# A change to a kernel

A Trainium2 kernel in raw Bass. Each change is traced through the code before it is run; then its result is given, and at the end why.

## The inputs

From the reference program:

~~~python
D_MODEL = 2048
BATCH = 1
SEQ = 256
DEPTH = 1
HEAD_DIM = 128
D_MIX = D_MODEL
POOL_WIDTH = D_MIX // 4
N_POOL_GROUPS = 4
POOL_GROUP_DIM = POOL_WIDTH // N_POOL_GROUPS
POOL_WINDOWS = (2, 4, 8, 16)
ATTN_WIDTH = D_MIX // 2
N_ATTN_HEADS = ATTN_WIDTH // HEAD_DIM
LRU_WIDTH = D_MIX - POOL_WIDTH - ATTN_WIDTH
N_LRU_BLOCKS = 4
LRU_BLOCK_DIM = LRU_WIDTH // N_LRU_BLOCKS
LRU_CONV_WIDTH = 4
LRU_C = 8.0
D_FF = ((8 * D_MODEL // 3 + 255) // 256) * 256
FFN_CONV_WIDTH = 3
Q_BLOCK = 128
N_IN = POOL_WIDTH + 3 * ATTN_WIDTH + N_ATTN_HEADS + 2 * LRU_WIDTH
EPS = 1e-6
DEPTH_2 = 2
CHUNK = 64
N_MEM = 256
N_BRANCH = 4
BRANCH_WIDTH = D_MODEL // 4
N_HEADS = BRANCH_WIDTH // HEAD_DIM
IDX_HEADS = 8
IDX_DIM = 64
TOPK_MAX = 256
ROPE_BASE = 10000.0
W = BRANCH_WIDTH
SPLIT_SIZES = (W, W, W, W, IDX_HEADS * IDX_DIM, IDX_DIM, IDX_HEADS,
               W, W, W, W,
               W, W, W, W,
               W, W,
               N_BRANCH * D_MODEL)
def setup_inputs(seed=0):
    out = dict(first_inputs(seed))
    for name, value in second_inputs(seed + 1).items():
        if name != "x":
            out[name + "_2"] = value
    return out
def setup_inputs(seed=0):
    import zlib
    import numpy as np
    out = dict(_drawn_inputs(seed))
    spreads = {}
    factors = {'lru_conv_b': 4.928,
     'lru_ba': 23.192,
     'lru_bi': 8.0,
     'ffn_conv_b': 7.256,
     'qk_norm_g_2': 8.0,
     'ret_norm_g_2': 5.935,
     'hgrn_norm_g_2': 5.833}
    for name, (base, spread) in spreads.items():
        noise = np.random.default_rng([zlib.crc32(name.encode()), seed]).standard_normal(out[name].shape)
        drawn = base * np.exp(spread * noise) if base else spread * noise
        out[name] = jnp.asarray(drawn.astype(out[name].dtype))
    for name, factor in factors.items():
        out[name] = (out[name] * factor).astype(out[name].dtype)
    return out
~~~

## The kernel

This version passes the check below. Parts that the changes do not touch are left out, as marked.

~~~python
import itertools
from contextlib import ExitStack
import numpy as np
import concourse.bass as bass
from concourse import mybir
F32 = mybir.dt.float32
F32R = mybir.dt.float32r
ALU = mybir.AluOpType
ACT = mybir.ActivationFunctionType
AX = mybir.AxisListType
P = 128
S = 256
TB = S // P
D = 2048
KD = D // P
NW = 512
NB = D // NW
KC = 2
GT = KD // KC
RING = 4
HD = 128
NH = 4
# ... lines 23 to 26 left out
X_HOME = 19
X_FROM, X_TO, X_LEFT = 14, 32, 56
RAW_DEEP, RAW_DEEP_TO = RING + 1, 80
LAYERS = 2
# ... lines 31 to 33 left out
IDX_DIM = 64
# ... lines 35 to 44 left out
SCALE = float(HD) ** -0.5
FRONT = ("mk0", "mk1", "mv0", "y", "p", "q0", "x", "k0", "v0", "q1", "k1", "v1", "o0", "o1", "o2", "o3", "mv1",
# ... lines 47 to 77 left out
def ada_slots(n):
    if n < X_FROM:
        first = (14, 16, 4, 6)[n % 4]
    elif n < X_TO:
        first = (X_HOME, X_HOME + 2, 4, 6, 14, 16)[(n - X_FROM) % 6]
    elif n < X_LEFT:
        first = (X_HOME, X_HOME + 2, 14, 16)[(n - X_TO) % 4]
# ... lines 85 to 100 left out
        self.kind, self.branch, self.n, self.first, self.tiles = kind, branch, n, first, tiles
        self.acts, self.dves = acts, dves
        self.end = first + tiles
SECTIONS = ((4, 0, 1, 2, 3), (0, 1, 2, 3), (0, 2, 1, 3), (0, 1))
def layer_uses():
    uses, at, acts, dves = [], 0, 0, 0
# ... lines 107 to 112 left out
    for kind, branch, n, tiles in order:
        if kind in ("col", "gate"):
            acts += 1
        else:
            dves += 1
        uses.append(Use(kind, branch, n, at, tiles, acts, dves))
        at += tiles
    assert at == LTILES
# ... lines 121 to 128 stand in the diff
TAKES = {use.end - 1 + RING + (3 if use.first == 0 else 0): use for use in USES if use.kind in ("col", "gate")}
GATE_ACTS = {(use.branch, use.n): use.acts for use in USES if use.kind == "gate"}
T_A, T_B, T_C, T_M, T_OUT = (next(use.first for use in USES if use.branch == b) for b in range(5))
T_Y = [next(use.first for use in USES if use.kind == "branch" and use.branch == b) for b in range(4)]
VEC = {}
_at = 0
for _name, _n in (("g_mix", KD), ("g_ffn", KD), ("final_g", KD), ("pool_scale", 4),
                  ("conv_w", 16), ("conv_b", 4), ("ba", 4), ("bi", 4), ("lam", 4),
                  ("ffn_w", 3 * FF // P), ("ffn_b", FF // P), ("lb", LAYERS * NH),
                  ("mk_g", LAYERS), ("b_ada", ADA // P)):
# ... lines 139 to 158 left out
def seen_block(sb_, tb):
    return slice((sb_ + tb) * P, (sb_ + tb + 1) * P)
SEEN = [(0, 0), (0, 1), (1, 1)]
class Steps:
    def __init__(self, eng, sem):
        self.eng, self.sem, self.base, self.count, self.outer = eng, sem, 0, 0, []
    def __call__(self, ins):
        ins.then_inc(self.sem, 1)
        self.count += 1
    def settle(self):
        self.eng.wait_ge(self.sem, self.base + self.count)
# ... lines 170 to 177 left out
def build(nc, t):
    with ExitStack() as ctx:
        def sb(name, shape, dt=F32):
            return ctx.enter_context(nc.sbuf_tensor(name, shape, dt))
        def sem(name):
            return ctx.enter_context(nc.semaphore(name))
        x = sb("x_rows", [P, TB, D])
        hT_hi = sb("hT_hi", [P, KD, S], F32R)
        hT_lo = sb("hT_lo", [P, KD, S], F32R)
# ... lines 187 to 204 left out
        pg = [ctx.enter_context(nc.psum_tensor(f"pg{b}", [P, TB, NW], F32)) for b in range(2)]
        pm_all = ctx.enter_context(nc.psum_tensor("pm", [P, 4, NW], F32))
        pm = [pm_all[:, b, :] for b in range(4)]
        def view(kb, *dims):
            n = int(np.prod(dims))
            assert int(kb * 256) + n <= 19456
            v = R[:, int(kb * 256):int(kb * 256) + n]
            names = "abcd"[:len(dims)]
            if len(dims) == 1:
                return v
            return v.rearrange(f"p ({' '.join(names)}) -> p {' '.join(names)}",
                               **{k: d for k, d in zip(names[1:], dims[1:])})
# ... lines 217 to 231 left out
        ident, ones = C("ident"), C("ones")
# ... lines 233 to 320 left out
        g_cv = view(32, 4, S)
        a_f = view(36, 4, S)
# ... lines 323 to 326 left out
        junk = view(36, TB, D)
        U = view(0, 5, TB, NW)
        QK2 = view(20, 2, NH, S)
        PT2 = view(20, NH, TB, S)
        qiT = view(20, 4, S)
        kiT = view(24, S)
        score = view(28, TB, S)
        ki2 = view(30, TB, P)
        small_u = view(31, TB, SMALL)
# ... lines 336 to 341 stand in the diff
        yT_lo = view_r(72, 4, S)
        mT_hi = view_r(0, KD, S)
        mT_lo = view_r(16, KD, S)
        rows_b = view(28, 2, TB, NW)
        rope_t = view(16, TB, NW)
        PT_b = view(28, NH, TB, S)
        T = [view(0, NH, S), view(16, NH, S), view(20, NH, S), view(24, NH, S)]
        spans = (view(10, NH * S // 4), view(8, NH * S // 2))
        A_c = view(28, NH, TB, S)
        sq_c = view(0, NH * S)
        PT_m = view(24, NH, TB, S)
# ... lines 353 to 365 left out
        vec_in, con_in, late_in, cons1_in, mem1_in, band_in, fw_in, lw_in = map(
            sem, ("vec_in", "con_in", "late_in", "cons1_in", "mem1_in", "band_in", "fw_in", "lw_in"))
        x_in = [sem(f"x_in{tb}") for tb in range(TB)]
        mem_in = [sem(f"mem_in{i}") for i in range(4)]
        ada_in = {i: sem(f"ada_in{i}") for i in sorted({load[0] for n in range(len(BLOCKS)) for load in ada_loads(n)})}
        raw_in = [sem(f"raw_in{i}") for i in range(RING)]
        ffn_ada_in = {i: sem(f"ffn_ada_in{i}") for i in range(14, 19)}
        front_in = [sem(f"front_in{i}") for i in range(RAW_DEEP)]
        out_stored, out_half, last_ready = map(sem, ("out_stored", "out_half", "last_ready"))
        hi_done, lo_done, tile_used = map(sem, ("hi_done", "lo_done", "tile_used"))
        evac_act, evac_dve = map(sem, ("evac_act", "evac_dve"))
        dve_step, act_step = map(sem, ("dve_step", "act_step"))
        section = sem("section")
        waited = sem("waited")
        c_hi_done, c_lo_done, c_hi_used, warm_in = map(sem, ("c_hi_done", "c_lo_done", "c_hi_used", "warm_in"))
        c_in, c_ps, c_ready, ada_used, gate_T, mod_taken, mod2_ready = map(
            sem, ("c_in", "c_ps", "c_ready", "ada_used", "gate_T", "mod_taken", "mod2_ready"))
        hT_hi_done, hm_ready, xr_ready = map(sem, ("hT_hi_done", "hm_ready", "xr_ready"))
        ssq_done, var_done, std_done = map(sem, ("ssq_done", "var_done", "std_done"))
# ... lines 385 to 391 stand in the diff
            sem, ("silu_done", "y_ready", "y_T_ps", "y_T_sb", "y_split"))
        gate_sb, gate_out, gate_in, F_split = map(sem, ("gate_sb", "gate_out", "gate_in", "F_split"))
        lam_in, lam_out = map(sem, ("lam_in", "lam_out"))
        zf_ps, zf_in, zf_out, F_ready, F_ps, F_sb, wf_hi_done, wf_ready = map(
            sem, ("zf_ps", "zf_in", "zf_out", "F_ready", "F_ps", "F_sb", "wf_hi_done", "wf_ready"))
        pool_ps, pool_sb = map(sem, ("pool_ps", "pool_sb"))
        lru_ps, lru_act, lru_dve = map(sem, ("lru_ps", "lru_act", "lru_dve"))
        ff_ps, ff_tap, ff_conv, ff_silu, aT_ready = map(
            sem, ("ff_ps", "ff_tap", "ff_conv", "ff_silu", "aT_ready"))
        small_ps, small_sb, idx_ps, idx_sb, rel_ps, rel_sb, rel_used = map(
            sem, ("small_ps", "small_sb", "idx_ps", "idx_sb", "rel_ps", "rel_sb", "rel_used"))
        rope_done, ret_ps, ret_sb = map(sem, ("rope_done", "ret_ps", "ret_sb"))
        K_ready, K_packed, A_ps, A_sb = map(sem, ("K_ready", "K_packed", "A_ps", "A_sb"))
        merged_ready, mT_ps, mT_hi_done, mT_ready = map(
            sem, ("merged_ready", "mT_ps", "mT_hi_done", "mT_ready"))
        xb_ready, xT_ps, xT_hi_done, hk_ready, rs_ready, fg_in, x_normed = map(
            sem, ("xb_ready", "xT_ps", "xT_hi_done", "hk_ready", "rs_ready", "fg_in", "x_normed"))
        sw_hi_done, sw_ready, smallT_sb = map(sem, ("sw_hi_done", "sw_ready", "smallT_sb"))
# ... lines 410 to 442 left out
        def front_bank(u, tb=slice(None)):
            b = BANK[FRONT[u]]
            return pg[b][:, tb, :] if b < 2 else pm_all[:, (2, 0)[b - 2]:(4, 2)[b - 2], :][:, tb, :]
        AT0, AT = 2, 2
        @block.sync
        def _(sp):
# ... lines 449 to 454 left out
            for g in range(FT):
# ... lines 456 to 462 left out
                for n in CHUNK_TURNS.get(g, ()):
# ... lines 464 to 467 left out
                    for at, first, last in ada_loads(n):
                        sp.dma_start(half_slots(at, (last - first) // AH).rearrange("p a d -> p (a d)"),
                                     t["w_ada"][n][:, first:last]).then_inc(ada_in[at], 16)
# ... lines 471 to 486 left out
            def tiles(group, count=GT):
# ... lines 488 to 494 left out
            for n in range(NB - 1):
                sp.wait_ge(xb_ready, LAYERS * NB + n + 1)
# ... lines 497 to 503 left out
        def _(pool):
            pool.wait_ge(hT_ready, P_MIX + GT)
            pool.dma_start(band, t["band"]).then_inc(band_in, 16)
            def gate(h, dest):
# ... lines 508 to 510 left out
                pool.dma_start(dest, gates[h].partition_broadcast(P)).then_inc(gate_in, 16)
# ... lines 512 to 514 left out
            for n in range(BY_SP, len(BLOCKS)):
                pool.wait_ge(ada_used, ada_before(n) + 1)
                for at, first, last in ada_loads(n):
                    pool.dma_start(half_slots(at, (last - first) // AH).rearrange("p a d -> p (a d)"),
                                   t["w_ada"][n][:, first:last]).then_inc(ffn_ada_in[at], 16)
# ... lines 520 to 531 left out
        def _(act):
            def split(group, tiles, first=False):
                for g in tiles:
# ... lines 535 to 537 left out
                    act.activation(w_hi[:, g % RING, :, :].rearrange("p c n -> p (c n)"), raw[:, g % RING, :],
                                   ACT.Copy).then_inc(hi_done, 1)
            def take(group, b, dest, func=ACT.Copy):
                act.wait_ge(tile_used, (group + 1) * GT)
                act.activation(dest, flat(pg[b][:, :, :]), func).then_inc(evac_act, 1)
# ... lines 543 to 548 left out
            def row_std(occ):
                act.wait_ge(var_done, occ + 1)
                act.activation(rstd, ssq, ACT.Sqrt).then_inc(std_done, 1)
            def head_std(occ, n):
                act.wait_ge(hss_done, occ + 1)
                act.activation(hrs[:, 0:n], hss[:, 0:n], ACT.Sqrt).then_inc(hstd_done, 1)
            def y_transposed(occ, dest, gain=None):
                for q in range(2):
                    act.wait_ge(y_T_ps, occ * 2 + q + 1)
                    for c in range(2):
                        k = 2 * q + c
                        i = act.activation(dest[:, k, :], pm[2 + q][:, c * S:(c + 1) * S], ACT.Copy,
                                           scale=1.0 if gain is None else gain[:, k:k + 1])
                    i.then_inc(y_T_sb, 1)
            def gain_of_turned(value, dest, gain, done):
                act.wait_ge(turned_rows, value)
                for k in range(NH):
                    i = act.activation(dest[:, k, :], dest[:, k, :], ACT.Copy, scale=gain[:, k:k + 1])
                    if k % 2:
                        i.then_inc(done, 1)
            def heads_T(value, banks, dest, scale=1.0):
                for i, b in enumerate(banks):
                    act.wait_ge(T_ps, value + i + 1)
                    act.activation(flat(dest[:, 2 * i:2 * i + 2, :]), pm[b][:, :], ACT.Copy,
                                   scale=scale).then_inc(T_sb, 1)
# ... lines 574 to 612 left out
            def upto(t):
                nonlocal fed
                while fed < t:
                    g = fed
                    act.wait_ge(front_in[RAW_PLACE[g]] if g < FT else raw_in[g % RING], 16 * (RAW_TURN[g] if g < FT else 1))
                    if g >= RING:
                        act.wait_ge(tile_used, g - RING + 1)
                    act.activation(w_hi[:, g % RING, :, :].rearrange("p c n -> p (c n)"), raw_at(g),
                                   ACT.Copy).then_inc(hi_done, 1)
                    u = front_takes.get(g)
                    if u is not None:
                        act.wait_ge(tile_used, F_END[u])
                        name = FRONT[u]
                        if name == "x":
                            for b in range(4):
                                i = act.activation(X_[:, b, :], front_bank(u)[:, b // 2, b % 2 * S:(b % 2 + 1) * S],
                                                   ACT.Identity, bias=V("conv_b")[:, b:b + 1],
                                                   scale=V("conv_w")[:, 4 * b + 3:4 * b + 4])
                            i.then_inc(evac_act, 1)
                        else:
                            act.activation(flat(front_dest[name]), flat(front_bank(u)), ACT.Copy,
                                           scale=SCALE if name in ("q0", "q1") else 1.0).then_inc(evac_act, 1)
                    for l in range(LAYERS):
                        tb = g - F_END[FRONT.index(f"mk{l}")] - RING
                        if 0 <= tb < TB:
                            mem_head_squares(l, tb)
                    refill_at(g)
                    fed += 1
            def modulated(p, rows, first):
                n = first + 4 * p
                for c in range(2):
                    k = 2 * p + c
                    act.activation(hT_hi[:, k, :], rows[:, k, :], ACT.Identity, bias=mod[:, n + 2 + c:n + 3 + c],
                                   scale=mod[:, n + c:n + c + 1])
                for c in range(2):
                    k = 2 * p + c
                    i = act.activation(rows[:, k, :], rows[:, k, :], ACT.Identity, bias=mod[:, n + 2 + c:n + 3 + c],
                                       scale=mod[:, n + c:n + c + 1])
# ... lines 651 to 656 left out
            def turned_rows_T(q, first):
                act.wait_ge(rowsT_ps, GT + q + 1)
                src = pm[q % 2].rearrange("p (c s) -> p c s", c=KC)
# ... lines 660 to 766 left out
            act.activation(flat(wf_hi), flat(w_f), ACT.Copy).then_inc(wf_hi_done, 1)
# ... lines 768 to 781 left out
            for q in range(2):
                act.wait_ge(pool_ps, q + 1)
                act.activation(flat(pool_d[:, 2 * q:2 * q + 2, :]), pm[2 + q][:, :],
                               ACT.Copy).then_inc(pool_sb, 1)
# ... lines 786 to 794 left out
            for q in range(2):
                act.wait_ge(pool_ps, q + 3)
                for c in range(2):
                    g = 2 * q + c
                    for tb in range(TB):
                        i = act.activation(ordered(y_pool, tb)[:, g, :],
                                           turned(pm[2 + q].rearrange("p (c s) -> p c s", c=2), tb)[:, c, :], ACT.Copy,
                                           scale=V("pool_scale")[:, g:g + 1])
# ... lines 803 to 817 left out
            act.activation(flat(F_t), pm[2][:, 0:TB * 8], ACT.Copy, scale=-1.0).then_inc(F_sb, 1)
# ... lines 819 to 822 left out
            act.activation(flat(GR), flat(GR), ACT.Identity, bias=1.0, scale=0.044715).then_inc(lru_act, 1)
# ... lines 824 to 827 left out
            act.activation(flat(GR), flat(GR), ACT.Tanh, scale=0.7978845608028654).then_inc(lru_act, 1)
# ... lines 829 to 899 left out
            gate_row(1)
            split(g0 + 2, range(4, 6))
            tap(NFF - 1)
            split(g0 + 2, range(6, 8))
            silu(NFF - 1)
# ... lines 905 to 916 stand in the diff
                for tb in range(TB):
                    act.activation(junk[:, tb, 0:NW], x[:, tb, n * NW:(n + 1) * NW], ACT.Square,
                                   accum_out=ssq_n[:, tb * NB + n:tb * NB + n + 1]).then_inc(ssq_done, 1)
            def root(occ):
                act.wait_ge(var_done, occ + 1)
                act.activation(rstd, ssq, ACT.Sqrt).then_inc(std_done, 1)
            entry(0, 0)
            for l in range(LAYERS):
# ... lines 925 to 930 left out
                turn0 = l * TURNS
                fed = RING if l else 1
                def take_use(use):
                    act.wait_ge(tile_used, tile0 + use.end)
                    src = pg[(l * len(USES) + USES.index(use)) % 2]
                    if use.kind == "col":
                        if use.branch and use.n == 0:
                            act.wait_ge(section, end + END_A + use.branch - 1)
                        dest, func = U[:, SECTIONS[use.branch][use.n], :, :], ACT.Copy
                    else:
# ... lines 941 to 944 left out
                        dest, func = sg[:, use.n, :, :], ACT.Sigmoid
# ... lines 946 to 948 left out
                def upto(t):
                    nonlocal fed
                    while fed < t:
                        if l < LAYERS - 1 or fed < LTILES:
                            split((tile0 + fed) // GT, (fed % GT,))
                        use = TAKES.get(fed)
                        fed += 1
                        if use is not None:
                            take_use(use)
                def attn_at(t, occ, S_, PT, seen):
                    def exp(h):
                        act.wait_ge(max_done, occ * NH + h + 1)
                        for tb in range(TB):
                            row = S_[:, h, tb, 0:keys_seen(tb) if seen else S]
                            i = act.activation(row, row, ACT.Exp,
                                               bias=nmax[:, 2 * h + tb:2 * h + tb + 1],
# ... lines 965 to 971 stand in the diff
                    exp(0)
                    upto(t + 1)
                    exp(1)
                    upto(t + 2)
                    exp(2)
# ... lines 977 to 992 left out
                act.activation(flat(sw_hi), small_w[:, :], ACT.Copy).then_inc(sw_hi_done, 1)
# ... lines 994 to 1011 left out
                act.activation(smallT[0:SMALL, :], pm[0][0:SMALL, 0:S], ACT.Copy).then_inc(smallT_sb, 1)
# ... lines 1013 to 1015 left out
                for tb in range(TB):
                    i = act.activation(small_u[:, tb, :], pm[1][:, tb * SMALL:(tb + 1) * SMALL], ACT.Copy,
                                       scale=rs[:, tb:tb + 1])
                i.then_inc(small_sb, 1)
                upto(T_A + 20)
                for i in range(2):
                    act.wait_ge(idx_ps, l * 3 + i + 1)
                    act.activation(flat(qiT[:, 2 * i:2 * i + 2, :]), pm[i][:, :], ACT.Copy).then_inc(idx_sb, 1)
                act.wait_ge(idx_ps, l * 3 + 3)
                act.activation(kiT, pm[2][:, 0:S], ACT.Copy).then_inc(idx_sb, 1)
                for h in range(IDX_HEADS):
                    upto(T_A + 22 + h // 2 + (h >= 4))
                    act.wait_ge(rel_ps, l * IDX_HEADS + h + 1)
                    act.activation(flat(rel[:, h, :, :])[:, P:], pm[h % 4][:, P:], ACT.Relu,
                                   scale=float(IDX_DIM) ** -0.5).then_inc(rel_sb, 1)
# ... lines 1031 to 1037 left out
                act.activation(flat(U[:, 3, :, :]), flat(U[:, 3, :, :]), ACT.Silu).then_inc(silu_done, 1)
# ... lines 1039 to 1043 left out
                act.activation(flat(U[:, 3, :, :]), flat(U[:, 3, :, :]), ACT.Silu).then_inc(silu_done, 1)
# ... lines 1045 to 1049 left out
                act.wait_ge(turned_rows, turn0 + TURN_F)
                act.activation(flat(T[1]), flat(T[1]), ACT.Sigmoid).then_inc(T_sb, 1)
# ... lines 1052 to 1062 left out
                act.activation(flat(U[:, 3, :, :]), flat(U[:, 3, :, :]), ACT.Silu).then_inc(silu_done, 1)
# ... lines 1064 to 1069 left out
                upto(T_M + 19)
                act.wait_ge(turned_rows, turn0 + TURN_M)
                act.activation(flat(QK2[:, 0, :, :]), flat(QK2[:, 0, :, :]), ACT.Copy, scale=gq[:, 1:2]).then_inc(T_sb, 1)
                upto(T_M + 20)
                act.wait_ge(evac_act, evac0 + 27)
                act.activation(flat(U[:, 1, :, :]), flat(U[:, 1, :, :]), ACT.Silu).then_inc(silu_done, 1)
                attn_at(T_M + 24, AT0 + l * AT + 1, sections_as_scores(8), PT_m, False)
                for n in range(NB):
                    upto(T_Y[3] + 8 + 2 * n)
                    if n == 0:
                        act.wait_ge(section, end + END_M)
                    act.wait_ge(mT_ps, l * NB + n + 1)
                    act.activation(flat(mT_hi[:, 4 * n:4 * n + 4, :]), flat(pm_all[:, n % 2 * 2:n % 2 * 2 + 2, :]),
                                   ACT.Copy).then_inc(mT_hi_done, 1)
# ... lines 1084 to 1090 stand in the diff
        @block.tensor
        def _(pe):
            def passes(out, lhs, k, tb, slot, c, start, stop):
                hi, lo = (v[:, k, tb * P:(tb + 1) * P] for v in lhs)
                pe.matmul(out, hi, w_hi[:, slot, c, :], start=start, stop=False)
                pe.matmul(out, hi, w_lo[:, slot, c, :], start=False, stop=False)
                return pe.matmul(out, lo, w_hi[:, slot, c, :], start=False, stop=stop)
            def group(G, b, lhs, piece=None):
                for g in range(GT):
                    if piece is not None:
# ... lines 1101 to 1139 left out
            def outs(PT, v, causal_=False, packed=False):
                for tb in range(TB):
                    for h in range(NH):
                        blocks = range(tb + 1) if causal_ else range(TB)
                        for sb_ in blocks:
                            at = seen_block(sb_, tb) if packed else slice(sb_ * S + tb * P, sb_ * S + (tb + 1) * P)
# ... lines 1146 to 1151 left out
            def y_T(occ, rows):
                pe.wait_ge(y_ready, occ + 1)
                transposes(rows, (2, 3), y_T_ps)
            def gate_row(h):
                first = (M_GATE1, M_GATE2)[h]
                pe.wait_ge(ada_used, first + KD)
                pe.transpose(pm[0][0:KD, 0:P], mod[:, first:first + KD], ident).then_inc(gate_T, 1)
            done = 0
# ... lines 1160 to 1164 left out
            def upto(t):
                nonlocal done
                while done < t:
                    u, j = F_TILES[done]
                    before = BEFORE[u]
                    if j == 0 and before is not None:
                        if FRONT[before].startswith("o"):
                            pe.wait_ge(evac_dve, V_OUT + before - F_OUT + 1)
                        else:
                            pe.wait_ge(evac_act, F_ACTS[before])
                        if FRONT[before] == "x":
                            pe.wait_ge(lru_dve, 1)
                    if j == 0 and FRONT[u] == "p":
                        pe.wait_ge(T_sb, 2)
                    if j == 0 and FRONT[u] == "q0":
                        pe.wait_ge(T_sb, 4)
                    if j == 0 and FRONT[u] == "o3":
                        pe.wait_ge(y_ready, 2)
                    if FRONT[u] == "mk0" and j % 2 == 0:
                        pe.wait_ge(hT_ready, P_MEM0 + j // 2 + 1)
                    if FRONT[u] in ("y", "o0", "mv1", "g0"):
                        pe.wait_ge(hT_ready, {"y": P_MIX, "o0": P_Y, "mv1": P_MEM1, "g0": P_FF}[FRONT[u]] + j + 1)
                    pe.wait_ge(lo_done, done + 1)
                    for c in range(KC):
                        k = j * KC + c
                        if FRONT[u] in COLUMNS:
                            for b in range(4):
                                i = column_passes(front_bank(u)[:, b // 2, b % 2 * S:(b % 2 + 1) * S], k, done % RING, c, b)
                        else:
                            for tb in range(TB):
                                i = passes(front_bank(u, tb), hT, k, tb, done % RING, c, k == 0, k == KD - 1)
                    i.then_inc(tile_used, 1)
                    done += 1
            def attn_at(t, occ, v, keys, forget):
# ... lines 1199 to 1208 left out
                for h in range(NH):
                    upto(t + 4 + h)
                    pe.wait_ge(exp_done, occ * NH + h + 1)
                    for sb_, tb in SEEN:
                        i = pe.transpose(pm[h][:, seen_block(sb_, tb)], S1[occ][:, h, tb, sb_ * P:(sb_ + 1) * P], ident)
                    i.then_inc(P_T_ps, 1)
                upto(t + 10)
                pe.wait_ge(P_T_sb, (occ + 1) * NH)
# ... lines 1217 to 1372 left out
            def entry(l, n):
                pe.wait_ge(xb_ready, l * NB + n + 1)
                if n >= 2:
                    pe.wait_ge(hk_ready, l * NB + n - 1)
                for c in range(4):
                    k = 4 * n + c
                    for tb in range(TB):
                        i = pe.transpose(pm[n % 2 * 2 + c // 2][:, c % 2 * S + tb * P:c % 2 * S + (tb + 1) * P],
                                         x[:, tb, k * P:(k + 1) * P], ident)
                i.then_inc(xT_ps, 1)
# ... lines 1383 to 1387 left out
            for l in range(LAYERS):
# ... lines 1389 to 1392 left out
                turn0 = l * TURNS
                evac0 = A_L + l * A_PER
                v0 = V_L + l * V_PER
                done = 0
                def upto(t):
                    nonlocal done
                    while done < t:
                        u = USE_AT[done]
                        use = USES[u]
                        j = done - use.first
                        b = (l * len(USES) + u) % 2
                        if j == 0:
                            if u < 2:
                                pe.wait_ge(evac_dve, v0 - 1 + u)
                            elif USES[u - 2].kind in ("col", "gate"):
                                pe.wait_ge(evac_act, evac0 + USES[u - 2].acts)
                            else:
                                pe.wait_ge(evac_dve, v0 + USES[u - 2].dves)
                        if use.kind == "branch":
                            lhs = (yT_hi, yT_lo)
                            if j == 0 and use.n == 0:
                                pe.wait_ge(section, end + END_A + use.branch)
                        elif use.kind == "out":
                            lhs = (mT_hi, mT_lo)
                            if use.n == 0 and j % 2 == 0:
                                pe.wait_ge(mT_ready, l * NB + j // 2 + 1)
                        else:
                            lhs = hT
                            if u == 0 and j % 2 == 0:
                                pe.wait_ge(hk_ready, l * NB + j // 2 + 1)
                        pe.wait_ge(lo_done, tile0 + done + 1)
                        if l == LAYERS - 1 and done == LTILES - 1:
                            for tb in range(TB):
                                for c in range(KC):
                                    k = j * KC + c
                                    i = passes(pg[b][:, tb, :], lhs, k, tb, done % RING, c, False, c == KC - 1)
                                i.then_inc(last_ready, 1)
                            return
                        for c in range(KC):
                            k = j * KC + c
                            for tb in range(TB):
                                i = passes(pg[b][:, tb, :], lhs, k, tb, done % RING, c, k == 0,
                                           k == use.tiles * KC - 1)
                        i.then_inc(tile_used, 1)
                        done += 1
                def attn_at(t, occ, qT, kT, S_, PT, v, t_value, seen):
                    upto(t)
                    pe.wait_ge(T_sb, t_value)
                    for h in range(NH):
                        for tb in range(TB):
                            n = keys_seen(tb) if seen else S
# ... lines 1444 to 1458 stand in the diff
                    entry(0, 2)
                    upto(4)
                    entry(0, 3)
                else:
                    upto(2)
                    entry(l, 3)
                upto(6)
                pe.wait_ge(hk_ready, (l + 1) * NB)
                pe.wait_ge(sw_ready, l + 1)
                for k in range(KD):
                    out = pm[0][0:SMALL, 0:S]
                    pe.matmul(out, sw_hi[:, k, :], hT_hi[:, k, :], start=(k == 0), stop=False)
                    pe.matmul(out, sw_lo[:, k, :], hT_hi[:, k, :], start=False, stop=False)
                    i = pe.matmul(out, sw_hi[:, k, :], hT_lo[:, k, :], start=False, stop=(k == KD - 1))
# ... lines 1473 to 1509 left out
                pe.wait_ge(turned_rows, turn0 + TURN_B)
# ... lines 1511 to 1519 left out
                pe.wait_ge(turned_rows, turn0 + TURN_Q)
# ... lines 1521 to 1544 left out
                outs(heads_of(A_c), U[:, 1, :, :], causal_=True)
                attn_at(T_M + 19, AT0 + l * AT + 1, QK2[:, 0, :, :], mk_T[:, l, :, :], sections_as_scores(8),
                        PT_m, mv[:, l, :, :], tb0 + 6, False)
                for n in range(NB):
                    upto(T_Y[3] + 4 + 2 * n)
                    pe.wait_ge(merged_ready, l * NB + n + 1)
                    if n >= 2:
                        pe.wait_ge(mT_ready, l * NB + n - 1)
                    for c in range(4):
                        k = 4 * n + c
                        for tb in range(TB):
# ... lines 1556 to 1564 stand in the diff
            step = Steps(dve, dve_step)
            tt, stt, ts = dve.tensor_tensor, dve.scalar_tensor_tensor, dve.tensor_scalar
            def split(group, tiles):
                for g in tiles:
                    dve.wait_ge(hi_done, group * GT + g + 1)
                    tt(flat(w_lo[:, g % RING, :, :]), raw[:, g % RING, :],
                       flat(w_hi[:, g % RING, :, :]).bitcast(F32), ALU.subtract).then_inc(lo_done, 1)
            def advance(group, weigh=None):
                for i in range(GT):
                    split(group + (i >= 4), ((i + 4) % GT,))
                    if weigh is not None:
                        weigh(i)
            def split_act(src, hi, lo, sem_):
                step(dve.tensor_copy(hi, src))
                step.settle()
                tt(lo, src, hi.bitcast(F32), ALU.subtract).then_inc(sem_, 1)
            def row_norm(occ, squares):
                dve.wait_ge(ssq_done, squares)
                ts(ssq, ssq, 1.0 / D, EPS, ALU.mult, ALU.add).then_inc(var_done, 1)
                dve.wait_ge(std_done, occ + 1)
# ... lines 1585 to 1591 left out
            def head_std(occ, n):
                ts(hss[:, 0:n], hss[:, 0:n], 1.0 / HD, EPS, ALU.mult, ALU.add).then_inc(hss_done, 1)
                dve.wait_ge(hstd_done, occ + 1)
                step(dve.reciprocal(hrs[:, 0:n], hrs[:, 0:n]))
                step.settle()
            def by_head(out, src, scal, n, sem_=None):
                v = lambda a: a.rearrange("p (n d) -> p n d", d=HD)
                i = tt(v(out), v(src), scal.unsqueeze(2).to_broadcast([P, n, HD]), ALU.mult)
                if sem_ is None:
# ... lines 1601 to 1611 left out
            def weigh(n):
                chunk = ada_at(n)
                for at, _, _ in ada_loads(n):
                    if n < BY_SP:
                        dve.wait_ge(ada_in[at], 16 * ada_turn(at, n))
                    else:
                        dve.wait_ge(ffn_ada_in[at], 16 * (ada_turn(at, n) - ada_turn(at, BY_SP - 1)))
# ... lines 1619 to 1659 left out
            def upto(t):
                nonlocal fed
                while fed < t:
                    g = fed
                    dve.wait_ge(hi_done, g + 1)
                    tt(flat(w_lo[:, g % RING, :, :]), raw_at(g),
                       flat(w_hi[:, g % RING, :, :]).bitcast(F32), ALU.subtract).then_inc(lo_done, 1)
                    if g in outs_at:
                        residual(outs_at[g])
                    for i in weighs.get(g, ()):
                        if i == 0:
                            dve.wait_ge(c_ready, 1)
                        weigh(i)
                    refill_at(g)
                    fed += 1
# ... lines 1675 to 1689 left out
            def logits_at(t, occ, S_, mask, forget):
                for h in range(NH):
                    upto(t + h)
                    dve.wait_ge(logit_ps, occ * NH + h + 1)
# ... lines 1694 to 1705 left out
            def sums_of(occ):
                dve.wait_ge(exp_done, (occ + 1) * NH)
# ... lines 1708 to 1800 left out
            for k in (2, 1, 0):
                upto(62 - k)
                d = 3 - k
                for b in range(4):
                    src = front_bank(FRONT.index("x"))[:, b // 2, (b % 2) * S:(b % 2 + 1) * S]
# ... lines 1806 to 1848 left out
            stt(flat(TH), flat(X_), 1.0, flat(TH), ALU.add, ALU.mult).then_inc(lru_dve, 1)
# ... lines 1850 to 1866 left out
            stt(ordered(y_lru, 1), turned(GR, 1), 0.5, turned(X_, 1), ALU.mult, ALU.mult).then_inc(lru_dve, 1)
# ... lines 1868 to 1911 left out
            def conv(j):
                dve.wait_ge(ff_tap, 2 * j + 2)
                for k in (1, 0):
                    d = 2 - k
                    for m in range(4):
                        src = pm[m // 2][:, (m % 2) * S:(m % 2 + 1) * S]
# ... lines 1918 to 1921 left out
            def product(j, hi=aT_hi, lo=aT_lo):
                dve.wait_ge(ff_silu, j + 1)
                dve.wait_ge(ff_ps, j * 4 + 4)
                for q in range(2):
                    for tb in range(TB):
                        step(tt(ordered(a_f, tb)[:, 2 * q:2 * q + 2, :], turned(g_cv, tb)[:, 2 * q:2 * q + 2, :],
                                turned(pm[2 + q].rearrange("p (c s) -> p c s", c=2), tb), ALU.mult))
                step.settle()
                split_act(a_f, hi, lo, aT_ready)
# ... lines 1931 to 2003 left out
                step.settle()
                xs = x[:, :, n * NW:(n + 1) * NW]
                tt(xs, xs, F_, ALU.add).then_inc(xb_ready, 1)
            def entry(l, n):
                dve.wait_ge(xT_hi_done, l * NB + n + 1)
# ... lines 2009 to 2015 stand in the diff
                    else:
                        i.then_inc(hk_ready, 1)
            dve.wait_ge(late_in, 16)
            dve.wait_ge(lw_in, 16 * 2)
            step(tt(gain_0, V("final_g"), LV("norm_g"), ALU.mult))
# ... lines 2021 to 2027 left out
            entry(0, 0)
            split(G_LAYER, range(1, 2))
            ff_out(2)
            for l in range(LAYERS):
# ... lines 2032 to 2068 left out
                def upto(t):
                    nonlocal fed
                    while fed < t:
                        if l < LAYERS - 1 or fed < LTILES:
                            split((tile0 + fed) // GT, (fed % GT,))
                        use = ENDS.get(fed - RING)
                        fed += 1
                        if use is not None and use.kind == "branch":
                            merge(use)
                        elif use is not None and use.kind == "out":
                            add_out(use)
                def attn_at(t, occ, S_, mask):
                    for h in range(NH):
                        upto(t + h)
                        dve.wait_ge(logit_ps, occ * NH + h + 1)
                        for tb in range(TB):
                            n = S if mask is None else keys_seen(tb)
                            src = pm[h][:, tb * S:tb * S + n]
                            if mask is not None:
                                step(tt(S_[:, h, tb, 0:n], src, mask[:, tb, 0:n], ALU.add))
                            else:
                                step(dve.tensor_copy(S_[:, h, tb, :], src))
                        step.settle()
                        if mask is None:
                            dve.tensor_reduce(nmax[:, 2 * h:2 * h + 2], S_[:, h, :, :], AX.X, ALU.max,
                                              negate=True).then_inc(max_done, 1)
                            continue
                        step(dve.tensor_reduce(nmax[:, 2 * h:2 * h + 1], S_[:, h, 0, 0:P], AX.X, ALU.max, negate=True))
                        dve.tensor_reduce(nmax[:, 2 * h + 1:2 * h + 2], S_[:, h, 1, :], AX.X, ALU.max,
                                          negate=True).then_inc(max_done, 1)
                    upto(t + 6)
# ... lines 2100 to 2107 stand in the diff
                        upto(t + n * tiles // TURN)
                        i, j = n // blocks, n % blocks
# ... lines 2110 to 2116 stand in the diff
                        tt(flat(o), flat(o), flat(z), ALU.mult).then_inc(y_ready, 1)
                    else:
                        step(tt(flat(o), flat(o), flat(z), ALU.mult))
                        turn(br_f, o, t - 6, 4)
                    upto(t)
                    if n < 3:
                        dve.wait_ge(y_T_sb, 2 + (l * 3 + n + 1) * 2)
                    else:
                        dve.wait_ge(turned_rows, turn0 + value)
                    step(dve.tensor_copy(yT_hi, br_f))
                    upto(t + 1)
                    step.settle()
                    tt(yT_lo, br_f, yT_hi.bitcast(F32), ALU.subtract).then_inc(section, 1)
# ... lines 2130 to 2142 left out
                if l == 0:
                    row_norm(2, FRONT_SSQ + 2)
                    dve.wait_ge(fg_in, 16)
                    dve.wait_ge(xT_ps, NB)
# ... lines 2147 to 2290 left out
                dve.wait_ge(T_sb, 4 + l * 6 + 5)
# ... lines 2292 to 2300 left out
                dve.wait_ge(turned_rows, turn0 + TURN_Q)
                tt(flat(T[3]), flat(T[2]), flat(T[1]), ALU.mult).then_inc(K_ready, 1)
                def pick(n):
                    for a in range(TB):
                        d = A_c[:, :, a, a * P:(a + 1) * P]
                        if n == 0:
                            src = pm[a][:, :].rearrange("p (h t) -> p h t", h=NH)
                            step(tt(d, src, ident.unsqueeze(1).to_broadcast([P, NH, P]), ALU.mult))
                        else:
                            w = 2 ** (n - 1)
                            src = pm[n % 2 * 2][:, :].rearrange("p (h a b r) -> p h a b r", h=NH, a=TB, r=w)
                            mask = levels[:, n - 1, a, :].bitcast(mybir.dt.uint32).rearrange("p (b r) -> p b r", r=w)
# ... lines 2313 to 2344 left out
                branch_out(2, o_c, U[:, 3, :, :], T_C + 58, TURN_YC)
                upto(T_M + 12)
                dve.wait_ge(evac_act, evac0 + 26)
                head_squares(flat(U[:, 0, :, :]), flat(view(16, TB, NW)), 0, 8)
                upto(T_M + 14)
                head_std(HN0 + l * HN + 3, 8)
# ... lines 2351 to 2360 stand in the diff
                    tt(flat(mT_lo[:, 4 * n:4 * n + 4, :]), flat(pm_all[:, n % 2 * 2:n % 2 * 2 + 2, :]),
                       flat(mT_hi[:, 4 * n:4 * n + 4, :]).bitcast(F32), ALU.subtract).then_inc(mT_ready, 1)
# ... lines 2363 to 2369 stand in the diff
    s = np.arange(S)
    con = np.zeros((P, NCON), np.float32)
    def put(name, v):
        con[:, CON[name][0]:CON[name][1]] = np.asarray(v, np.float64).reshape(P, -1)
    p = np.arange(P)
    put("ident", np.eye(P))
# ... lines 2376 to 2407 left out
def kernel(**inputs):
# ... lines 2409 to 2426 left out
    first = [ff("w_ffn_gate", 0), ff("w_ffn_up", 0)]
# ... lines 2428 to 2433 left out
    for l in range(LAYERS):
        w2 = a["w_in_2"][l]
        sizes = (512, 512, 512, 512, 512, 72, 512, 512, 512, 512, 512, 512, 512, 512, 512, 512)
        at = np.concatenate([[0], np.cumsum(sizes)])
# ... lines 2438 to 2481 left out
~~~

## The check

Each version is built for the chip and then run in the instruction-level simulator with its race detector on. The run must end, and the outputs must be finite and agree with the reference within bounds. A version can fail by a data race, a semaphore race, a deadlock, NaN or inf, wrong values, a read of memory that it has not written, or a refusal by the build. The simulator fills memory that was never written with NaN and refuses most reads of bytes that still belong to an earlier tile. The race detector takes semaphore waits and drains, with what follows from them, as order. Queue order serves between TensorE's matmuls and transposes, except in the row-tile case below; on another engine it does not order a compute instruction's write after an earlier compute instruction's read, whatever the distance. It also counts as data races, when nothing orders them, two engines on one PSUM bank and 32-partition quadrant, reads included; two matmuls from different row tiles of one tiling mode into one bank and quadrant; and two Pool instructions in which different Q7 cores both read or both write the same 16 partitions, the cores being counted from each operand's start partition. A wait on an engine's compute instruction covers its earlier compute instructions. Most reads of SBUF or PSUM bytes last written under another tensor's name are refused, padding included.

## Change 1, to the kernel above

~~~diff
--- before.py
+++ after.py
@@ -121,8 +121,8 @@
     return uses
 QUAD = 32
 TURN = (P // QUAD) ** 2
-TURN_B, TURN_YB, TURN_F, TURN_Q, TURN_YC, TURN_M, TURN_YM, TURNS = (
-    TURN * n for n in (2, 3, 4, 5, 6, 7, 8, 8))
+TURN_B, TURN_YB, TURN_F, TURN_Q, TURN_YC, TURN_M, TURN_P, TURN_YM, TURNS = (
+    TURN * n for n in (2, 3, 4, 5, 6, 7, 9, 10, 10))
 USES = layer_uses()
 USE_AT = [u for u, use in enumerate(USES) for _ in range(use.tiles)]
 ENDS = {use.end - 1: use for use in USES}
@@ -336,6 +336,7 @@
         br_f = view(32, 4, S)
         m_tmp = view(32, TB, NW)
         rel = view(36, IDX_HEADS, TB, S)
+        x_cols = view(36, 4, S)
         sg = view(36, NB, TB, NW)
         merged = view(52, TB, D)
         yT_hi = view_r(68, 4, S)
@@ -385,7 +386,8 @@
         rows_ready, rowsT_ps, hf_done, hT_ready = map(sem, ("rows_ready", "rowsT_ps", "hf_done", "hT_ready"))
         hss_done, hstd_done, hn_ready, mem_ss, spl_done = map(
             sem, ("hss_done", "hstd_done", "hn_ready", "mem_ss", "spl_done"))
-        T_ps, T_sb, turned_rows = map(sem, ("T_ps", "T_sb", "turned_rows"))
+        T_ps, T_sb, turned_rows, x_turned_rows = map(
+            sem, ("T_ps", "T_sb", "turned_rows", "x_turned_rows"))
         logit_ps, max_done, exp_done, P_T_ps, P_T_sb, o_ps = map(
             sem, ("logit_ps", "max_done", "exp_done", "P_T_ps", "P_T_sb", "o_ps"))
         silu_done, y_ready, y_T_ps, y_T_sb, y_split = map(
@@ -905,12 +907,16 @@
             split(g0 + 3, range(8))
             split(G_LAYER, range(1))
             def entry(l, n):
-                act.wait_ge(xT_ps, l * NB + n + 1)
+                by_dve = l > 0 and n < NB - 1
+                if by_dve:
+                    act.wait_ge(x_turned_rows, TURN * (n + 1))
+                else:
+                    act.wait_ge(xT_ps, n + 1 if l == 0 else NB + 1)
                 gain = gain_0 if l == 0 else LV("norm_g")
                 for c in range(4):
                     k = 4 * n + c
-                    i = act.activation(hT_hi[:, k, :], pm[n % 2 * 2 + c // 2][:, c % 2 * S:(c % 2 + 1) * S], ACT.Copy,
-                                       scale=gain[:, k:k + 1])
+                    src = x_cols[:, c, :] if by_dve else pm[n % 2 * 2 + c // 2][:, c % 2 * S:(c % 2 + 1) * S]
+                    i = act.activation(hT_hi[:, k, :], src, ACT.Copy, scale=gain[:, k:k + 1])
                 i.then_inc(xT_hi_done, 1)
             def block_squares(l, n):
                 act.wait_ge(xb_ready, l * NB + n + 1)
@@ -965,7 +971,9 @@
                                                accum_out=psum_of[:, 2 * h + tb:2 * h + tb + 1])
                         i.then_inc(exp_done, 1)
                     def probs(h):
-                        act.wait_ge(P_T_ps, occ * NH + h + 1)
+                        if not seen:
+                            return
+                        act.wait_ge(P_T_ps, (occ - AT0) // AT * NH + AT0 * NH + h + 1)
                         n = 3 * P if seen else 2 * S
                         act.activation(flat(PT[:, h, :, :])[:, 0:n], pm[h][:, 0:n], ACT.Copy).then_inc(P_T_sb, 1)
                     upto(t)
@@ -1084,7 +1092,7 @@
                 if l < LAYERS - 1:
                     act.wait_ge(lw_in, 16 * (2 + 2 * (l + 1)))
                 for n in range(NB - 1 if l < LAYERS - 1 else 0):
-                    upto(T_OUT + 8 * n + 14)
+                    upto(T_OUT + 8 * n + 17)
                     entry(l + 1, n)
                     block_squares(l + 1, n)
                 upto(LTILES + RING)
@@ -1444,15 +1452,18 @@
                             i = pe.matmul(pm[h][:, tb * S:tb * S + n], qT[:, h, tb * P:(tb + 1) * P], kT[:, h, 0:n],
                                           start=True, stop=True)
                         i.then_inc(logit_ps, 1)
-                    for h in range(NH):
+                    for h in range(NH if seen else 0):
                         upto(t + 3 + h)
                         pe.wait_ge(exp_done, occ * NH + h + 1)
-                        for sb_, tb in SEEN if seen else itertools.product(range(TB), range(TB)):
-                            at = seen_block(sb_, tb) if seen else slice(sb_ * S + tb * P, sb_ * S + (tb + 1) * P)
-                            i = pe.transpose(pm[h][:, at], S_[:, h, tb, sb_ * P:(sb_ + 1) * P], ident)
+                        for sb_, tb in SEEN:
+                            i = pe.transpose(pm[h][:, seen_block(sb_, tb)], S_[:, h, tb, sb_ * P:(sb_ + 1) * P], ident)
                         i.then_inc(P_T_ps, 1)
-                    upto(t + 9)
-                    pe.wait_ge(P_T_sb, (occ + 1) * NH)
+                    if seen:
+                        upto(t + 9)
+                        pe.wait_ge(P_T_sb, ((occ - AT0) // AT + AT0 + 1) * NH)
+                    else:
+                        upto(t + 17)
+                        pe.wait_ge(turned_rows, turn0 + TURN_P)
                     outs(heads_of(PT), v, causal_=seen, packed=seen)
                 if l == 0:
                     upto(1)
@@ -1556,9 +1567,6 @@
                             i = pe.transpose(pm[n % 2 * 2 + c // 2][:, c % 2 * S + tb * P:c % 2 * S + (tb + 1) * P],
                                              merged[:, tb, k * P:(k + 1) * P], ident)
                     i.then_inc(mT_ps, 1)
-                for n in range(NB - 1 if l < LAYERS - 1 else 0):
-                    upto(T_OUT + 8 * n + 10)
-                    entry(l + 1, n)
                 upto(LTILES)
         @block.vector
         def _(dve):
@@ -2009,7 +2017,9 @@
                 gain = gain_0 if l == 0 else LV("norm_g")
                 for c in range(4):
                     k = 4 * n + c
-                    i = stt(hT_lo[:, k, :], pm[n % 2 * 2 + c // 2][:, c % 2 * S:(c % 2 + 1) * S], gain[:, k:k + 1],
+                    src = (x_cols[:, c, :] if l > 0 and n < NB - 1
+                           else pm[n % 2 * 2 + c // 2][:, c % 2 * S:(c % 2 + 1) * S])
+                    i = stt(hT_lo[:, k, :], src, gain[:, k:k + 1],
                             hT_hi[:, k, :].bitcast(F32), ALU.mult, ALU.subtract)
                     if c < 3:
                         step(i)
@@ -2100,8 +2110,19 @@
                     dve.wait_ge(exp_done, (occ + 1) * NH)
                     step(dve.reciprocal(rsum, psum_of))
                     step.settle()
+                    if mask is None:
+                        for tb in range(TB):
+                            for i in range(P // QUAD):
+                                upto(t + 6 + 4 * tb + i)
+                                for j in range(P // QUAD):
+                                    first = tb * P + QUAD * i
+                                    dve.transpose(
+                                        PT_m[QUAD * j:QUAD * (j + 1), :, :, first:first + QUAD],
+                                        S_[QUAD * i:QUAD * (i + 1), :, tb, :].rearrange(
+                                            "p h (k j c) -> p j h k c", k=TB, c=QUAD)[:, j],
+                                    ).then_inc(turned_rows, 1)
                 turn0 = l * TURNS
-                def turn(dest, src, t, tiles):
+                def turn(dest, src, t, tiles, done=turned_rows):
                     step.settle()
                     blocks = P // QUAD
                     for n in range(TURN):
@@ -2110,7 +2131,7 @@
                         dve.transpose(
                             dest[QUAD * j:QUAD * (j + 1), :, :].rearrange("p k (a i t) -> p i a k t", a=TB, i=blocks)[:, i],
                             src[QUAD * i:QUAD * (i + 1), :, :].rearrange("p a (k j c) -> p j a k c", k=NH, j=blocks)[:, j],
-                        ).then_inc(turned_rows, 1)
+                        ).then_inc(done, 1)
                 def branch_out(n, o, z, t, value=None):
                     dve.wait_ge(silu_done, l * 4 + n + 1)
                     if value is None:
@@ -2351,10 +2372,9 @@
                 by_head(flat(U[:, 0, :, :]), flat(U[:, 0, :, :]), hrs[:, 0:8], 8)
                 turn(QK2[:, 0, :, :], U[:, 0, :, :], T_M + 15, 4)
                 attn_at(T_M + 23, AT0 + l * AT + 1, sections_as_scores(8), None)
-                upto(T_M + 32)
+                upto(T_M + 40)
                 attn_out(4 + l * 8 + 6, U[:, 0, :, :])
-                upto(T_M + 33)
-                branch_out(3, U[:, 0, :, :], U[:, 1, :, :], T_M + 40, TURN_YM)
+                branch_out(3, U[:, 0, :, :], U[:, 1, :, :], T_M + 47, TURN_YM)
                 for n in range(NB):
                     upto(T_Y[3] + 8 + 2 * n)
                     dve.wait_ge(mT_hi_done, l * NB + n + 1)
@@ -2363,7 +2383,11 @@
                 if l < LAYERS - 1:
                     dve.wait_ge(lw_in, 16 * (2 + 2 * (l + 1)))
                 for n in range(NB - 1 if l < LAYERS - 1 else 0):
-                    upto(T_OUT + 8 * n + 14)
+                    upto(T_OUT + 8 * n + 12)
+                    if n:
+                        dve.wait_ge(hk_ready, (l + 1) * NB + n)
+                    turn(x_cols, x[:, :, n * NW:(n + 1) * NW], T_OUT + 8 * n + 12, 5)
+                    upto(T_OUT + 8 * n + 18)
                     entry(l + 1, n)
                 upto(LTILES + RING)
 def constants():
~~~

### Trace

1. The diff, hunk by hunk.
 - Constants: `TURN_P` = 16·9 = 144 is new, `TURN_YM` and `TURNS` become 160.
 - Views: `x_cols = view(36, 4, S)` is new, in R.
 - Semaphores: `x_turned_rows` is new.
 - ACT `entry`: for l > 0 and n < 3 the source is `x_cols` and the wait is on `x_turned_rows`.
 - ACT `probs`: returns when `not seen`, and the `P_T_ps` count is renumbered.
 - ACT tail: entries move from `T_OUT + 8n + 14` to `+17`.
 - PE `attn_at`: for the unseen case the P transposes go and the wait becomes `turned_rows`. PE layer tail: `entry(l + 1, n)` for n < 3 goes.
 - DVE `entry`: source `x_cols`. DVE `attn_at`: 32 transposes into `PT_m`. `turn` takes `done`.
 - DVE memory branch: later uptos. DVE tail: a `turn` into `x_cols`, then `entry` after `+18`.

2. Do the `turned_rows` counts agree? The loops run TB·4·4 = 2·16 = 32 increments after `TURN_M` = 112, giving 144 = `TURN_P`. The `branch_out` turn adds 16, giving 160 = `TURN_YM` = `TURNS`. `turn0 = l * TURNS` follows. The x turn uses its own semaphore: 16 per n, with waits at 16, 32, 48 and l = 0 the only layer that does it. Agreed.

3. P transposes, shapes. Input: `S_[32i:.., :, tb, :]` as "p j h k c", then `[:, j]`: [32, 4, 2, 32]. Output: `PT_m[32j:.., :, :, first:first+32]`: [32, 4, 2, 32]. Element (32j+c, h, k, first+r) takes S_(32i+r, h, tb, 128k+32j+c). That is the layout `outs` uses, `sb_ * S + tb * P`. The Trainium skill's Vector engine page allows VectorE transposes only as 32×32 blocks, which these are. Correct.

4. Is `PT_m` (KiB 24 to 32) free when DVE writes it? `A_c` at 28 to 36 was read by PE in `outs(heads_of(A_c), ...)`. DVE has waited for `logit_ps`, which PE issues later, so those reads are covered. ACT's work up to exp is covered by `exp_done`. PE reads `PT_m` after `turned_rows` ≥ turn0 + 144. The logits banks were read by DVE before those transposes, so the same wait covers the reuse of PSUM too. Closed by `pe.wait_ge(turned_rows, turn0 + TURN_P)`.

5. Is there a deadlock around the memory attention? PE issues logits after `upto(T_M + 19)`, then runs to T_M+36. DVE's last P transpose stands after upto(T_M+23+6+4+3) = T_M+36, so every tile PE needs before its wait is split by DVE. ACT's `probs` returns at once, so the removed `P_T_ps` increments are awaited by nobody there. The renumbering for seen, (occ−2)//2·4 + 8 + h + 1, gives 9 to 12 for l = 0 and 13 to 16 for l = 1, contiguous after the front's 8. No cycle in the printed lines.

6. `branch_out(3, ...)` at T_M+47: its turn covers uptos T_M+41 to T_M+44, then 47 and 48, then `section`. PE's first branch tile waits for `section`. With two column and four gate uses of eight tiles that tile would be T_M+48, which needs only earlier splits. The order of uses is left out (lines 107 to 112), so this closes only on the constants.

7. The x turn and its timing, n = 0. `add_out` for out use n runs at fed − RING = T_OUT+8n+7, so at fed = T_OUT+8n+11, inside DVE's `upto(T_OUT + 8 * n + 12)`. It is the last writer of that block of x. Then `turn` settles and writes `x_cols` over uptos +12 to +16. ACT stands at +17 and waits `x_turned_rows` ≥ 16. DVE needs hi of tiles up to +15 only, so ACT does not starve it. n = 1 and n = 2 repeat this at +8 and +16, and for l = 0 both streams run past LTILES. No deadlock.

8. Who else uses KiB 36 to 40? `view(36, ...)` starts at float 36·256 = 9216. `x_cols` is 4·256 = 1024 floats: 9216 to 10240. `sg` and `rel` start there but are dead by then: DVE has waited `mT_hi_done`, which follows PE's wait for the last `merged_ready`. A third user is `junk = view(36, TB, D)`. `block_squares` writes `junk[:, tb, 0:NW]`: tb = 0 is floats 9216 to 9728, tb = 1 is 11264 to 11776. The first run is exactly `x_cols[:, 0:2, :]`.

9. Does something order ACT's reads of `x_cols` before ACT's write of `junk`? ACT tail for n = 0: `entry(1, 0)` waits x_turned_rows ≥ 16 and reads `x_cols[:, 0..3, :]` in four activations, the last incrementing `xT_hi_done`. Then `block_squares(1, 0)` has one wait, `act.wait_ge(xb_ready, l * NB + n + 1)` = 5. That increment comes from DVE's `add_out`, before the turn, so it cannot follow from ACT's reads. The tb = 0 Square then writes floats 9216 to 9728. Only ACT queue order stands between, and the check says that order does not place a write after an earlier read on this engine. These are unordered accesses to the same bytes. Before the change, `entry` read PSUM and the overlap did not exist.

10. What of DVE's read of `x_cols` in its `entry`? DVE first runs `upto(T_OUT + 8 * n + 18)`, whose split of tile +17 waits hi_done ≥ tile0+T_OUT+8n+18. ACT had made only +17 tiles, and makes tile +17 after `block_squares`. So DVE's `stt` is ordered after the `junk` write: it reads row squares in place of the transposed columns c = 0 and 1. With the waits as printed this read is not a race but a deterministic corruption: `hT_lo` would hold squares times gain minus `hT_hi`. The same happens for n = 1 and n = 2.

11. DVE's next turn overwrites `x_cols` after waiting `hk_ready` of block n, so its own earlier reads are covered. ACT's `junk` write is ordered before it by hi_done of tile +17. That place is sound.

12. Do the PSUM banks freed from PE's removed entries matter? ACT and DVE `entry` for n = 3 still read pm[2] and pm[3] after `xT_ps`, where ACT waits NB + 1 = 5 and PE's sole l = 1 entry is the fifth increment. In PE's `entry(l, 3)` the wait `hk_ready` ≥ l·NB + 2 stands, and DVE increments `hk_ready` as before. Closed.

13. Weighing: the counts, the P transposes and the bank order hold. The fault is the overlap of `x_cols` with `junk` at KiB 36. It gives an ACT write after an ACT read with nothing ordering them, on every schedule, and later squared values in `hT_lo`. The race is met first, when `block_squares(1, 0)` runs; wrong values would be what a run without the detector shows. Forecast: a data race in SBUF.

Verdict before the run: it fails with a data race (chance of passing: 4 in 100).

### Result

The version deadlocked.

~~~text
DeadlockException: Deadlock detected!
simulate(): machine quiescent with 56 timeline(s) still parked — deadlock:
  core 0 I-12426: parked on SemWait { wait: SyncWait { sync_type: semaphore, id: 141, ant_name: Some("lo_done"), wait_mode: sem_ge_imm, wait_value: Some(698), wait_reg: None }, receive_overhead_ns: 29 }
  core 0 I-1244
~~~

## Trying a fix

The message is cut; its one whole line parks on `lo_done` 698. With 50 groups of 8 tiles before the layers and `T_OUT` = 280, a count resting on left-out tables, that is likely tile `T_OUT` + 17 of layer 0. Its split is what DVE asks for in `upto(T_OUT + 8 * n + 18)` before `entry(1, 0)`, while ACT stops short of that tile at its new `+ 17`. The printed increments for `x_turned_rows` 16 come earlier, and so does that for `xb_ready` 5 in the left-out `add_out`, so a left-out line likely closes the cycle, wanting `hk_ready` where it was. Both entries stood at `+ 14`. A repair has to restore that place, with the turn inside +12 to +13. It must also part `x_cols` from `junk` (steps 8 to 10), and it makes the turn wait for `add_out`'s `xb_ready`, in case `step.settle()` does not cover that write.

~~~diff
--- before.py
+++ after.py
@@ -337,5 +337,5 @@
         m_tmp = view(32, TB, NW)
         rel = view(36, IDX_HEADS, TB, S)
-        x_cols = view(36, 4, S)
+        x_cols = view(38, 4, S)
         sg = view(36, NB, TB, NW)
         merged = view(52, TB, D)
@@ -1093,5 +1093,5 @@
                     act.wait_ge(lw_in, 16 * (2 + 2 * (l + 1)))
                 for n in range(NB - 1 if l < LAYERS - 1 else 0):
-                    upto(T_OUT + 8 * n + 17)
+                    upto(T_OUT + 8 * n + 14)
                     entry(l + 1, n)
                     block_squares(l + 1, n)
@@ -2385,8 +2385,9 @@
                 for n in range(NB - 1 if l < LAYERS - 1 else 0):
                     upto(T_OUT + 8 * n + 12)
+                    dve.wait_ge(xb_ready, (l + 1) * NB + n + 1)
                     if n:
                         dve.wait_ge(hk_ready, (l + 1) * NB + n)
-                    turn(x_cols, x[:, :, n * NW:(n + 1) * NW], T_OUT + 8 * n + 12, 5)
-                    upto(T_OUT + 8 * n + 18)
+                    turn(x_cols, x[:, :, n * NW:(n + 1) * NW], T_OUT + 8 * n + 12, 2)
+                    upto(T_OUT + 8 * n + 14)
                     entry(l + 1, n)
                 upto(LTILES + RING)
~~~

ACT and DVE both enter at `+ 14`, as in the passing version, and the turn needs tiles only up to +12. `x_cols` now takes floats 9728 to 10752, between the two `junk` rows at 9216 to 9728 and 11264 to 11776, so the squares touch none of it. The main risk is a left-out line that counts `xT_ps` increments which PE no longer makes; moving the entries would not cure that. A second fault in the memory attention may also show. Chance of passing: 50 in 100.

The patched version deadlocked.

~~~text
DeadlockException: Deadlock detected!
simulate(): machine quiescent with 59 timeline(s) still parked — deadlock:
  core 0 I-12386: parked on DeviceAcquire { device: Engine { engine: PE, component: WAIT_STAGE }, role: OTHER, parts: DeviceParts { mask: 65535, mode: 0 } }
  core 0 I-12386: parked on SemWait { wait: SyncWait { sync_type: semaphore, id: 141, ant_name: Some("lo_done"), wait_mode: sem_ge_imm, wait_value: Some(695), wait_reg: None }, receive_overhead_ns: 29 }
  core 0 I-12387: parked on DeviceAcquire { device: Engine { engine: PE, component: WAIT_STAGE }, role: OTHER, parts: DeviceParts { mask: 65535, mode: 0 } }
  core 0 I-12388: parked on DeviceAcquire { device: Engine { engine: PE, component: WAIT_STAGE }, role: OTHER, parts: DeviceParts { mask: 65535, mode: 0 } }
[cut]
~~~

### A second try, on top of the first

The run shows the first cause was wrong: the stall moved with the entries, from `lo_done` 698 to 695, so no left-out wait on the old place is at fault. DVE has split tiles up to `T_OUT` + 13, so it passed the added `xb_ready` 5 and all 16 transposes. ACT stops after the same tile, in `entry(1, 0)`, at `act.wait_ge(x_turned_rows, TURN * (n + 1))`. Nothing ever increments that semaphore: the change gave `turn` the parameter `done=turned_rows`, but the call for `x_cols` passes none, so its 16 go to `turned_rows`. DVE then waits for `xT_hi_done` 5, and PE for `lo_done` 695. Step 2 took the call for correct. It would also put `turned_rows` up to 48 ahead of `turn0` = 160 in layer 1. The repair passes `x_turned_rows` in that one call. The other `turn` calls rightly keep the default.

~~~diff
--- before.py
+++ after.py
@@ -2388,5 +2388,5 @@
                     if n:
                         dve.wait_ge(hk_ready, (l + 1) * NB + n)
-                    turn(x_cols, x[:, :, n * NW:(n + 1) * NW], T_OUT + 8 * n + 12, 2)
+                    turn(x_cols, x[:, :, n * NW:(n + 1) * NW], T_OUT + 8 * n + 12, 2, x_turned_rows)
                     upto(T_OUT + 8 * n + 14)
                     entry(l + 1, n)
~~~

`x_turned_rows` now reaches 16, 32 and 48 as ACT's three waits ask, and `turned_rows` enters layer 1 at 160 = `turn0`. Entries at +14, +22 and +30 need only tiles that both streams have by then. `x_cols` at 9728 to 10752 stays clear of both `junk` rows, and the turn waits for `add_out`'s `xb_ready`. What is left as risk is a race in layer 1 or in the memory attention that the stall hid, or a left-out wait on `xT_ps`. Chance of passing: 77 in 100.

The patched version passed the check.

The pass confirms that the missing `x_turned_rows` argument was the stall. It is the only line that differs from the run before. The `view(38, 4, S)` move answers steps 8 to 10, while the `xb_ready` wait rests on a guess at left-out `add_out` and adds no order, since `add_out` already waits for its own write through `evac_dve`. The return to `+ 14` came from the first try's guess and packs the turn's spread. "A repair has to restore that place" is unsupported: the stall did not come from the place of the entries. "The printed increments for `x_turned_rows` 16" is false: none existed. The patched version was not run on a chip.

## Why change 1 failed

The rule comes from the code: a wait needs increments on its own semaphore, and a defaulted parameter sends them elsewhere unless the call names it. Before the change ACT's `entry` waited for `xT_ps`, which PE's `entry(l + 1, n)` incremented, so wait and increment matched. A chip would hang too, since the hang is in the program; the Trainium skill's hang page names unsatisfiable semaphore waits as a usual cause.

The trace in hindsight. Step 2 went wrong: "The x turn uses its own semaphore: 16 per n". It took the new parameter's existence for its use. Its "`turn0 = l * TURNS` follows" is false too, since as written the x turns would add to `turned_rows` beyond 160. Step 7, "No deadlock", rests on this and is false; step 1 listed "`turn` takes `done`" and never matched it with its caller.

Steps 8 to 10 describe a second fault: `junk[:, 0, 0:NW]` is floats 9216 to 9728, inside `x_cols`. It is not reached, as ACT parks first, so step 13's "on every schedule" is false; what it would have done was not run. Step 13 is also false where it says that the counts hold and that "The race is met first". Step 10's "With the waits as printed" is false as well: under the printed waits ACT never makes tile +17, so DVE never reaches that read. The patched version lacks that overlap: `view(38, 4, S)` is 9728 to 10752, between the two `junk` pieces.

The first try repeated step 2's slip by crediting `x_turned_rows` with printed increments, and so looked for the cycle in left-out lines. The second run put the stall at the new place of the entries, which pointed back to ACT's own wait.

To carry over. When a change adds a semaphore and a defaulted parameter to carry it, find for each new wait the call that actually passes the semaphore and count its increments there.
